# A change to a kernel

A Trainium2 kernel in raw Bass. Each change is traced through the code before it is run; then its result is given, and at the end why.

## The inputs

From the reference program:

~~~python
D_MODEL = 1024
BATCH = 1
SEQ = 512
DEPTH = 1
GMLP_GROUPS = 4
GMLP_GROUP_DIM = 128
GMLP_WIDTH = GMLP_GROUPS * GMLP_GROUP_DIM
CHUNK = 128
N_HEADS = 8
Q_RANK = 256
KV_RANK = 128
HEAD_V = 64
ATTN_WIDTH = N_HEADS * HEAD_V
IDX_HEADS = 4
IDX_DIM = 64
TOPK_MAX = 256
Q_BLOCK = 128
N_EXPERTS = 32
TOP_K = 4
D_EXPERT = 1024
SWIGLU_LIMIT = 7.0
SWIGLU_ALPHA = 1.702
MOE_BLOCK = 128
EPS = 1e-6
OFF_UV = 0
OFF_CQ = OFF_UV + 2 * GMLP_WIDTH
OFF_CKV = OFF_CQ + Q_RANK
OFF_KIDX = OFF_CKV + KV_RANK
OFF_WIDX = OFF_KIDX + IDX_DIM
OFF_GATE = OFF_WIDX + IDX_HEADS
IN_WIDTH = OFF_GATE + 2 * D_MODEL
kernel_name = "hybrid_gmlp_dsa_moe_block"
_drawn_inputs = setup_inputs
def setup_inputs(seed: int = 0) -> dict:
    key = jax.random.key(seed)
    ks = jax.random.split(key, 24)
    f32 = jnp.float32
    def nrm(k, shape, fan_in):
        return jax.random.normal(k, shape, f32) * (fan_in ** -0.5)
    def gain(k, n):
        return 1.0 + 0.1 * jax.random.normal(k, (n,), f32)
    return {
        "x": jax.random.normal(ks[0], (BATCH, SEQ, D_MODEL), f32),
        "norm1_g": gain(ks[1], D_MODEL),
        "w_in": nrm(ks[2], (D_MODEL, IN_WIDTH), D_MODEL),
        "q_lat_g": gain(ks[3], Q_RANK),
        "w_uq": nrm(ks[4], (Q_RANK, N_HEADS, KV_RANK), Q_RANK),
        "q_norm_g": gain(ks[5], KV_RANK),
        "kv_norm_g": gain(ks[6], KV_RANK),
        "w_uv": nrm(ks[7], (N_HEADS, KV_RANK, HEAD_V), KV_RANK),
        "w_q_idx": nrm(ks[8], (Q_RANK, IDX_HEADS, IDX_DIM), Q_RANK),
        "k_idx_g": gain(ks[9], IDX_DIM),
        "gmlp_v_g": gain(ks[10], GMLP_GROUP_DIM),
        "w_spatial": nrm(ks[11], (GMLP_GROUPS, CHUNK, CHUNK), CHUNK),
        "b_spatial": 1.0 + 0.1 * jax.random.normal(ks[12], (GMLP_GROUPS, CHUNK), f32),
        "w_proj_a": nrm(ks[13], (GMLP_WIDTH, D_MODEL), GMLP_WIDTH),
        "w_proj_b": nrm(ks[14], (ATTN_WIDTH, D_MODEL), ATTN_WIDTH),
        "w_out": nrm(ks[15], (D_MODEL, D_MODEL), D_MODEL),
        "norm2_g": gain(ks[16], D_MODEL),
        "w_router": nrm(ks[17], (D_MODEL, N_EXPERTS), D_MODEL),
        "b_router": 0.01 * jax.random.normal(ks[18], (N_EXPERTS,), f32),
        "w_exp1": nrm(ks[19], (N_EXPERTS, D_MODEL, 2 * D_EXPERT), D_MODEL),
        "b_exp1": 0.01 * jax.random.normal(ks[20], (N_EXPERTS, 2 * D_EXPERT), f32),
        "w_exp2": nrm(ks[21], (N_EXPERTS, D_EXPERT, D_MODEL), D_EXPERT),
        "b_exp2": 0.01 * jax.random.normal(ks[22], (N_EXPERTS, D_MODEL), f32),
    }
def setup_inputs(seed=0):
    import zlib
    import numpy as np
    out = dict(_drawn_inputs(seed))
    spreads = {}
    factors = {'b_exp1': 8.0, 'b_exp2': 8.0}
    for name, (base, spread) in spreads.items():
        noise = np.random.default_rng([zlib.crc32(name.encode()), seed]).standard_normal(out[name].shape)
        drawn = base * np.exp(spread * noise) if base else spread * noise
        out[name] = __import__('jax').numpy.asarray(drawn.astype(out[name].dtype))
    for name, factor in factors.items():
        out[name] = (out[name] * factor).astype(out[name].dtype)
    return out
~~~

## The kernel

This version passes the check below. Parts that the changes do not touch are left out, as marked.

~~~python
from contextlib import ExitStack
import concourse.bass as bass
from concourse import mybir
P = 128
D = 1024
S = 512
NT = S // P
KD = D // P
G = 4
H = 8
QR = 256
KVR = 128
# ... lines 13 to 16 left out
NE = 32
TK = 4
# ... lines 19 to 30 left out
UW = 2048
PER_E = 12
RAW = 6
# ... lines 34 to 59 left out
def build(nc, x, norm1_g, w_in, q_lat_g, w_uq, q_norm_g, kv_norm_g, w_uv, w_q_idx, k_idx_g,
          gmlp_v_g, w_spatial, b_spatial, w_proj_a, w_proj_b, w_out, norm2_g,
          w_router, b_router, w_exp1, b_exp1, w_exp2, b_exp2, out):
    xn2_rows = nc.dram_tensor("xn2_rows", (S, D), F32, kind="Internal").ap()
    pair_rows = nc.dram_tensor("pair_rows", (S * TK, D), F32, kind="Internal").ap()
    x_rows = x.rearrange("a (t p) d -> p (a t) d", p=P)
    out_rows = out.rearrange("a (t p) d -> p (a t) d", p=P)
    with ExitStack() as whole:
        def keep(name, shape, dt=F32):
            return whole.enter_context(nc.sbuf_tensor(name, shape, dt))
        def sem(name):
            return whole.enter_context(nc.semaphore(name))
        banks = [whole.enter_context(nc.psum_tensor(f"bank{i}", [P, 512], F32)) for i in range(8)]
        ring = keep("ring", [P, RAW, UW])
        x_sb = keep("x_sb", [P, NT, D])
        ident = keep("ident", [P, P])
        ones = keep("ones", [P, P])
        cols = keep("cols", [P, 21])
        wr_sb = keep("wr_sb", [P, KD, NE])
        br_sb = keep("br_sb", [P, NE])
        over_flag = keep("over_flag", [P, 1], I32)
        rows_sb = keep("rows_sb", [P, NT, D])
        gain2 = keep("gain2", [P, D])
        bias_mem = keep("bias_mem", [P, (2 * DE + D) // 2])
        table_mem = keep("table_mem", [P, NT * 4 * NEP + NEP + 2 * P + 2 * NE + 2 * NT])
        r_ss = keep("r_ss", [P, NT])
        tables = {}
        at = 0
        for name, n in (("tab", NT * 3 * NEP), ("rk", NT * NEP), ("eq", NEP), ("slot_iota", P), ("before", P),
                        ("counts", NE), ("e_iota", NE), ("token", NT), ("pair_row", NT)):
            tables[name] = table_mem[:, at:at + n]
            at += n
        tab = tables["tab"].rearrange("p (t c e) -> p t c e", t=NT, c=3)
        rk = tables["rk"].rearrange("p (t e) -> p t e", t=NT)
        bias = bias_mem[0:96, :].bitcast(BF16)
        eq = tables["eq"][0:96, :]
        slot_iota, counts = tables["slot_iota"], tables["counts"]
        rows_stored = sem("rows_stored")
        landed = [sem(f"landed{j}") for j in range(RAW)]
        N1, N2, QL, QN, VG, KI = 0, 8, 16, 18, 19, 20
        mixers(nc, sem, banks, ring, x_sb, ident, ones, cols, wr_sb, br_sb, landed, (N1, N2, QL, QN, VG, KI),
               w_exp1, x_rows, norm1_g, w_in, q_lat_g, w_uq, q_norm_g, kv_norm_g, w_uv,
               w_q_idx, k_idx_g, gmlp_v_g, w_spatial, b_spatial, w_proj_a, w_proj_b, w_out, norm2_g,
               w_router, b_router, rows_sb, gain2, bias_mem, bias, table_mem, tables, tab, rk, r_ss, xn2_rows,
               rows_stored, b_exp1, b_exp2)
# ... lines 105 to 114 stand in the diff
            further_blocks(nc, sem, banks, ring, ident, tab, rk, bias, eq, slot_iota, counts,
                           xn2_rows, pair_rows, w_exp1, w_exp2)
        combine(nc, sem, x_sb, pair_rows, out_rows)
def mixers(nc, sem, banks, ring, x_sb, ident, ones, cols, wr_sb, br_sb, landed, col_of,
           w_exp1, x_rows, norm1_g, w_in, q_lat_g, w_uq, q_norm_g, kv_norm_g, w_uv,
           w_q_idx, k_idx_g, gmlp_v_g, w_spatial, b_spatial, w_proj_a, w_proj_b, w_out, norm2_g,
           w_router, b_router, rows_sb, gain2, bias_mem, bias, table_mem, tables, tab, rk, r_ss, xn2_rows,
           rows_stored, b_exp1, b_exp2):
    N1, N2, QL, QN, VG, KI = col_of
    with ExitStack() as ctx:
        def sb(name, shape, dt=F32):
            return ctx.enter_context(nc.sbuf_tensor(name, shape, dt))
        more = sb("more_units", [P, 6, UW])
        xnT = sb("xnT", [P, KD, S])
        gaT = sb("gaT", [P, KD, S])
        uT = sb("uT", [P, G, S])
        v_sb = sb("v_sb", [P, NT, S])
        lat = sb("lat", [P, 2048])
        kv = sb("kv", [P, NT, KVR])
        wuv = sb("wuv", [P, H, P])
        ss = sb("ss", [P, 48])
        widx = sb("widx", [P, NT, IH])
        top8 = sb("top8", [P, 8])
        mx = sb("mx", [P, NT, H])
        den = sb("den", [P, NT, H])
        qs = sb("qs", [P, NT, H])
        gbT = rows_sb[:, :, :].rearrange("p a (b n) -> p (a b) n", b=2)
        cqT = gain2[:, :].rearrange("p (a n) -> p a n", a=2)
        bspat = bias_mem[:, 0:512].rearrange("p (g n) -> p g n", g=G)
        wsT = bias_mem[:, 512:1024].rearrange("p (g n) -> p g n", g=G)
        kvT = bias_mem[:, 1024:1536]
        kidxT = table_mem[0:ID, 0:S]
        kvg = table_mem[:, S:S + KVR]
        vecs = table_mem[0:21, S + KVR:S + KVR + P]
        lat_sb = lat[:, 0:NT * LAT].rearrange("p (t n) -> p t n", t=NT)
        qidxT = gbT[0:ID, 0:4, :]
        relu = gbT[:, 4:8, :]
        pT = x_sb[:, 0:2, :].rearrange("p a (b n) -> p (a b) n", b=2)
# ... lines 153 to 156 left out
        bfull = more[0:96, 0:2, :].rearrange("p a b -> p (a b)")[:, 0:2 * DE + D]
        ybT = uT
        def units(u, n):
            return ring[:, u:u + n, :] if u < RAW else more[:, u - RAW:u - RAW + n, :]
# ... lines 161 to 172 left out
        wpa = chunk(6, G * D).rearrange("p (k n) -> p k n", k=G)
        wpb = chunk(8, G * D).rearrange("p (k n) -> p k n", k=G)
# ... lines 175 to 243 left out
        block = ctx.enter_context(nc.Block())
        @block.sync
        def _(sp):
# ... lines 247 to 264 left out
            sp.dma_start(br_sb[:, :], b_router.rearrange("(a n) -> a n", a=1).to_broadcast([P, NE])
# ... lines 266 to 283 left out
            sp.dma_start(gain2[:, :], norm2_g.rearrange("(a n) -> a n", a=1).to_broadcast([P, D])
# ... lines 285 to 292 left out
            for j in (4, 5):
                sp.dma_start(ring[:, j, :], w_exp1[0, j * P:(j + 1) * P, :]).then_inc(landed[j], 16)
            sp.wait_ge(pa_ready, KD)
            for part in range(3):
                sp.dma_start(bfull[32 * part:32 * part + 32, 0:2 * DE], b_exp1).then_inc(x_again, 16)
                sp.dma_start(bfull[32 * part:32 * part + 32, 2 * DE:2 * DE + D], b_exp2).then_inc(x_again, 16)
# ... lines 299 to 304 left out
            for t in range(NT - 1):
                sp.wait_ge(r_scaled, t + 1)
                sp.dma_start(rows[:, t, :], rows_sb[:, t, :]).then_inc(rows_stored, 16)
            sp.wait_ge(x2_ready, 2 * NT)
            for j in (0, 1, 2, 3):
                sp.dma_start(ring[:, j, :], w_exp1[0, j * P:(j + 1) * P, :]).then_inc(landed[j], 16)
            sp.wait_ge(r_scaled, NT)
            sp.dma_start(rows[:, NT - 1, :], rows_sb[:, NT - 1, :]).then_inc(rows_stored, 16)
# ... lines 313 to 315 left out
        def _(pool):
            pool.memset(vecs[:, :], 0.0).then_inc(vecs_zeroed, 1)
            pool.memset(ident[:, :], 0.0).then_inc(consts_set, 1)
            pool.memset(ones[:, :], 1.0).then_inc(consts_set, 1)
            pool.wait_ge(consts_set, 2)
            pool.affine_select(out=ident[:, :], in_=ident[:, :], compare_op=ALU.not_equal, fill=1.0, base=0,
# ... lines 322 to 342 left out
            small = ((tables["e_iota"], [[1, NE]], 0, 0), (tables["slot_iota"], [[1, P]], 0, 0),
                     (tables["token"], [[P, NT]], -int(BIG), 1), (tables["pair_row"], [[TK * P, NT]], -int(BIG), TK))
# ... lines 345 to 347 left out
            pool.memset(tables["before"], 1.0).then_inc(pool_step, 1)
            pool.memset(tables["eq"], 0.0).then_inc(pool_step, 1)
            pool.memset(tab, 0.0).then_inc(pool_step, 1)
            pool.memset(rk, -1.0).then_inc(pool_step, 1)
            pool.wait_ge(pool_step, 8)
            pool.affine_select(out=tables["before"], in_=tables["before"], compare_op=ALU.is_gt, fill=0.0, base=0,
                               pattern=[[1, P]], channel_multiplier=-1).then_inc(pool_step, 1)
            for part in range(3):
                pool.wait_ge(pool_step, 9 + part)
                pool.affine_select(out=tables["eq"][0:96, :], in_=tables["eq"][0:96, :], compare_op=ALU.not_equal,
# ... lines 358 to 362 left out
            step(pool.tensor_copy(bias[:, :], bfull))
            for part in (1, 2):
                for r in range(part, 3):
                    rows = slice(32 * r, 32 * r + 32)
                    step(pool.tensor_tensor(bfull[rows, :], bfull[rows, :], bias[rows, :], ALU.subtract))
                    step(pool.tensor_copy(bias[rows, :], bfull[rows, :]))
        @block.scalar
        def _(act):
# ... lines 371 to 431 left out
            for i, (b, g) in enumerate(HALVES):
                n = (b + 1) * P
                for h in range(4):
                    hh = 4 * g + h
                    act.wait_ge(bias_set, i + 1)
                    act.activation(probs[i % 2][:, h, 0:n], probs[i % 2][:, h, 0:n], ACT.Exp,
                                   scale=qs[:, b, hh:hh + 1], bias=mx[:, b, hh:hh + 1],
# ... lines 439 to 454 left out
        def _(dve):
            step = Steps(dve, dve_step)
            def mean(dst, src, n, signal):
                dve.tensor_scalar(dst, src, 1.0 / n, EPS, ALU.mult, ALU.add).then_inc(signal, 1)
            dve.memset(wuv[:, :, :], 0.0).then_inc(wuv_zeroed, 1)
            dve.wait_ge(x_squared, NT)
            mean(ss[:, 12:16], ss[:, 12:16], D, x_root)
# ... lines 462 to 502 left out
            for n, b in enumerate(QBLOCKS):
                w = (b + 1) * P
                for h in range(IH):
# ... lines 506 to 509 left out
                    else:
                        ins = dve.scalar_tensor_tensor(acc, relu[:, h, 0:w], widx[:, b, h:h + 1], acc,
                                                       ALU.mult, ALU.add)
# ... lines 513 to 541 left out
            for g in range(G):
                dve.wait_ge(mix_ready, g + 1)
                mixed = banks[4 + g][:, :].rearrange("p (t n) -> p t n", t=NT)
                step(dve.scalar_tensor_tensor(mixed, mixed, cols[:, VG:VG + 1],
                                              bspat[:, g:g + 1, :].to_broadcast([P, NT, P]), ALU.mult, ALU.add))
# ... lines 547 to 553 left out
            for i, (b, g) in enumerate(HALVES):
# ... lines 555 to 557 left out
                for h in range(4):
                    hh = 4 * g + h
                    dve.wait_ge(s_ready, 4 * i + h + 1)
                    dve.tensor_tensor_reduce(probs[i % 2][:, h, 0:n], banks[h][:, 0:n], mask[:, b, 0:n], 1.0, TAKEN,
                                             ALU.add, ALU.max, mx[:, b, hh:hh + 1]).then_inc(s_masked, 1)
# ... lines 563 to 568 left out
            for c in range(KD):
                dve.wait_ge(pb_ready, c + 1)
                step(dve.tensor_tensor(gbT[:, c, :], gbT[:, c, :], banks[4 + c % 4][:, :], ALU.mult))
                dve.tensor_tensor(gaT[:, c, :], gaT[:, c, :], gbT[:, c, :], ALU.add).then_inc(merged, 1)
            for j in range(2 * NT):
# ... lines 574 to 576 left out
                dve.tensor_tensor(x_sb[:, t, 512 * n:512 * n + 512], x_sb[:, t, 512 * n:512 * n + 512],
                                  banks[j % 4][:, :], ALU.add).then_inc(x2_taken, 1)
# ... lines 579 to 581 left out
                mean(r_ss[:, t:t + 1], r_ss[:, t:t + 1], D, r_root)
# ... lines 583 to 591 left out
        def _(pe):
# ... lines 593 to 598 left out
            pe.transpose(banks[7][:, 0:21], vecs[:, :], ident[0:21, 0:21]).then_inc(colsT_ready, 1)
            for j in range(2 * NT):
# ... lines 601 to 604 left out
                for k in range(4):
                    last = pe.transpose(banks[j % 4][:, k * P:(k + 1) * P],
                                        x_sb[:, t, (4 * half + k) * P:(4 * half + k + 1) * P], ident[:, :])
# ... lines 608 to 615 left out
            for j in range(2):
                pe.wait_ge(lat_scaled, NT)
                for t in range(NT):
                    last = pe.transpose(banks[j][:, t * P:(t + 1) * P], lat_sb[:, t, j * P:(j + 1) * P], ident[:, :])
                last.then_inc(latT_ready, 1)
            pe.wait_ge(lat_scaled, 3 * NT)
            for t in range(NT):
                last = pe.transpose(banks[2][0:ID, t * P:(t + 1) * P], lat_sb[:, t, C_KI:C_KI + ID], ident[:, :])
            last.then_inc(latT_ready, 1)
            for t in range(NT):
                last = pe.transpose(banks[3][:, t * P:(t + 1) * P], kv[:, t, :], ident[:, :])
# ... lines 627 to 644 left out
            def query_squares(h):
# ... lines 646 to 648 left out
                for t in range(NT):
                    last = pe.matmul(banks[0][:, t * H + h:t * H + h + 1], qsq[:, h % 2, t * P:(t + 1) * P],
                                     ones[:, 0:1], start=True, stop=True)
# ... lines 652 to 663 left out
            for g in range(G):
                pe.transpose(banks[1][:, g * P:(g + 1) * P], wsp[:, g, :], ident[:, :]).then_inc(wsT_ready, 1)
# ... lines 666 to 711 left out
            def mix_values(i):
# ... lines 713 to 716 left out
                for kt in range(b + 1):
# ... lines 718 to 720 left out
                    for h in range(4):
                        last = pe.transpose(banks[4 + j % 2][:, h * P:(h + 1) * P],
                                            probs[i % 2][:, h, kt * P:(kt + 1) * P], ident[:, :])
# ... lines 724 to 735 left out
            pe.wait_ge(small_loaded, 16 * 11)
            for j in range(4):
                pe.wait_ge(s_masked, NT * H)
                pe.wait_ge(o_taken, len(HALVES))
                product(banks[j][:, :], [(wuv[:, 2 * j + a, :], oT[:, 2 * j + a, :]) for a in range(2)]
                        ).then_inc(yb_ready, 1)
            pe.wait_ge(pb_loaded, 16)
            pe.wait_ge(yb_taken, 4)
            for c in range(KD):
                if c >= 4:
                    pe.wait_ge(merged, c - 3)
                product(banks[4 + c % 4][:, :], [(wpb[:, k, c * P:(c + 1) * P], ybT[:, k, :]) for k in range(G)]
                        ).then_inc(pb_ready, 1)
            pe.wait_ge(out_w_loaded, 32)
            pe.wait_ge(merged, KD)
            def transposes(t):
                pe.wait_ge(r_scaled, t + 1)
                for half in range(2):
                    if t:
                        pe.wait_ge(r_T_taken, 2 * t + half - 1)
                    for k in range(4):
                        last = pe.transpose(banks[4 + half][:, k * P:(k + 1) * P],
                                            rows_sb[:, t, (4 * half + k) * P:(4 * half + k + 1) * P], ident[:, :])
                    last.then_inc(r_T_ready, 1)
            def route(t):
                pe.wait_ge(r_T_taken, 2 * t + 2)
                for k in range(KD):
                    last = pe.matmul(banks[6][:, t * NE:(t + 1) * NE], xn2T[:, k, t * P:(t + 1) * P], wr_sb[:, k, :],
                                     start=(k == 0), stop=(k == KD - 1))
                last.then_inc(route_ready, 1)
            for j in range(2 * NT):
                t, n = j // 2, j % 2
                if j >= 4:
                    pe.wait_ge(x2_taken, j - 3)
                product(banks[j % 4][:, :], [(gaT[:, k, t * P:(t + 1) * P], wout[:, k, 512 * n:512 * n + 512])
                                             for k in range(KD)]).then_inc(x2_ready, 1)
                if n == 0 and t >= 1:
                    transposes(t - 1)
                if n == 1 and t >= 1:
# ... lines 775 to 782 stand in the diff
        logits = sb("logits", [P, NT, NE])
        top = sb("top", [P, NT, 8])
        top_at = sb("top_at", [P, NT, 8], U32)
        top_col = sb("top_col", [P, NT, 8])
        gate = sb("gate", [P, NT, TK])
        gsum = sb("gsum", [P, NT])
# ... lines 789 to 794 stand in the diff
        r_step = sem("r_step")
        block = ctx.enter_context(nc.Block())
        @block.sync
        def _(sp):
# ... lines 799 to 804 stand in the diff
                                   ).then_inc(wl_set, 1)
        @block.scalar
        def _(act):
            act.wait_ge(landed[0], 16)
            act.activation(wh[:, 0, :], ring[:, 0, :], ACT.Copy).then_inc(wh_set, 1)
            act.wait_ge(top_set, 1)
            act.activation(gate[:, :, :], gate[:, :, :], ACT.Exp).then_inc(exp_set, 1)
            for i in range(1, AHEAD):
                act.wait_ge(landed[i], 16)
                act.activation(wh[:, i, :], ring[:, i, :], ACT.Copy).then_inc(wh_set, 1)
        @block.vector
        def _(dve):
            step = Steps(dve, r_step)
            def per_choice(a):
                return a.unsqueeze(3).to_broadcast([P, NT, a.shape[2], NE])
            def per_expert(a):
                return a.unsqueeze(2).to_broadcast([P, NT, NE])
            step(dve.tensor_tensor(logits[:, :, :], banks[6][:, 0:NT * NE].rearrange("p (t e) -> p t e", t=NT),
                                   br_sb[:, :].unsqueeze(1).to_broadcast([P, NT, NE]), ALU.add))
            for t in range(NT):
                ins = dve.max(top[:, t, :], logits[:, t, :])
            step(ins)
            dve.tensor_tensor(gate[:, :, :], top[:, :, 0:TK], top[:, :, 0:1].to_broadcast([P, NT, TK]), ALU.subtract
                              ).then_inc(top_set, 1)
            for t in range(NT):
                ins = dve.max_index(top_at[:, t, :], top[:, t, :], logits[:, t, :])
            step(ins)
            step(dve.tensor_copy(top_col[:, :, :], top_at[:, :, :]))
# ... lines 833 to 839 stand in the diff
            step(dve.reciprocal(gsum[:, :], gsum[:, :]))
            step(dve.tensor_tensor(gate[:, :, :], gate[:, :, :], gsum[:, :].unsqueeze(2).to_broadcast([P, NT, TK]),
                                   ALU.mult))
            step(dve.tensor_tensor(weighted[:, :, :, :], hot[:, :, :, :], per_choice(gate[:, :, :]), ALU.mult))
            dve.tensor_reduce(tab[:, :, 2, 0:NE], weighted[:, :, :, :].rearrange("p t k e -> p t e k"), AX.X, ALU.add)
            dve.tensor_tensor(tab[:, :, 0, 0:NE], routed[:, :, :], per_expert(tables["token"]), ALU.mult)
            step(dve.tensor_tensor(tab[:, :, 1, 0:NE], routed[:, :, :], per_expert(tables["pair_row"]), ALU.mult))
            for k in range(1, TK):
                step(dve.scalar_tensor_tensor(tab[:, :, 1, 0:NE], hot[:, :, k, :], float(k), tab[:, :, 1, 0:NE],
                                              ALU.mult, ALU.add))
            dve.wait_ge(rank_ready, 2)
            step(dve.scalar_tensor_tensor(rk[:, :, 0:NE], banks[4][:, 0:NT * NE].rearrange("p (t e) -> p t e", t=NT),
                                          1.0, routed[:, :, :], ALU.add, ALU.mult))
            step(dve.tensor_scalar(rk[:, :, 0:NE], rk[:, :, 0:NE], -1.0, None, ALU.add))
            step(dve.tensor_copy(counts, banks[5][:, 0:NE]))
            step(dve.tensor_reduce(over_f[:, :], counts, AX.X, ALU.max))
# ... lines 856 to 871 stand in the diff
            return ctx.enter_context(nc.sbuf_tensor(name, shape, dt))
        pick = sb("pick", [P, NT, P])
        sel_h = sb("sel_h", [96, P], BF16)
        sel_y = sb("sel_y", [96, P], BF16)
        row_in = sb("row_in", [P, 1], U32)
# ... lines 877 to 883 stand in the diff
        hu = sb("hu", [P, DE])
        sg = sb("sg", [P, DE])
# ... lines 886 to 893 stand in the diff
                                           in_offset=bass.IndirectOffsetOnAxis(ap=row_in[:, 0:1], axis=0),
                                           bounds_check=S - 1, oob_is_err=False)
        def scatter(pool):
            return pool.indirect_dma_start(out=pair_rows,
                                           out_offset=bass.IndirectOffsetOnAxis(ap=row_out[:, 0:1], axis=0),
# ... lines 899 to 905 stand in the diff
        xT_ready, xh_set, xl_set = sem("xgT_ready"), sem("xh_set"), sem("xl_set")
        selh_set, sely_set = sem("selh_set"), sem("sely_set")
        unit_used = sem("unit_used")
        hg_set, hu_set, hgu_set = sem("hg_set"), sem("hu_set"), sem("hgu_set")
        sig_done, act_set = sem("sig_done"), sem("act_set")
        aT_ready, ah_set, al_set = sem("aT_ready"), sem("ah_set"), sem("al_set")
        y_set, row_out_set = sem("y_set"), sem("row_out_set")
        FIRST = KD
        def number(e, i):
            return i if type(e) is int and e == 0 else e * PER_E + (i + FIRST - PER_E)
        def slot(i, turn0, n):
            return (i if turn0 else i + FIRST) % n
        block = ctx.enter_context(nc.Block())
        @block.sync
        def _(sp):
            def load(e, i, src, turn0=False):
                sp.wait_ge(wl_set, number(e, i) + (1 - RAW))
                q = slot(i, turn0, RAW)
                dst = ring[:, q, :]
                if src.shape[0] == P and len(src.shape) == 3:
                    dst = dst.rearrange("p (k n) -> p k n", k=2)
                sp.dma_start(dst, src).then_inc(landed[q], 16)
            def w1_rows(e, k):
                return w_exp1[bass.ds(e, 1), k * P:(k + 1) * P, :].rearrange("a p n -> (a p) n")
            def w2_rows(e, q):
                return w_exp2[bass.ds(e, 1), 2 * q * P:2 * (q + 1) * P, :].rearrange("a (k p) n -> p (a k) n", p=P)
            for k in range(RAW, KD):
                load(0, k, w1_rows(0, k), turn0=True)
            with sp.Fori(1, NE) as e:
                for k in range(KD):
                    load(e, k, w1_rows(e, k))
                for q in range(4):
                    load(e, KD + q, w2_rows(e - 1, q))
            for q in range(4):
# ... lines 940 to 949 stand in the diff
                    pool.wait_ge(xT_ready, 2 * e)
                gather(pool).then_inc(gathered, 16)
            with pool.Fori(1, NE) as e:
                pool.wait_ge(slots_taken, e + 3)
                pool.wait_ge(xT_ready, e * 2 + 4)
                carry_waits(pool, 0, gather_carried)
                gather(pool).then_inc(gathered, 16)
                pool.wait_ge(row_out_set, e)
                pool.wait_ge(y_set, e * 2)
                carry_waits(pool, 1, scatter_carried)
                scatter(pool).then_inc(scattered, 16)
            pool.wait_ge(row_out_set, NE)
            pool.wait_ge(y_set, 2 * NE)
            scatter(pool).then_inc(scattered, 16)
            pool.wait_ge(gathered, 16 * NEP)
            pool.wait_ge(scattered, 16 * NE)
        @block.scalar
        def _(act):
            def split_high(e, i, turn0=False):
                q, w = slot(i, turn0, RAW), slot(i, turn0, SPLIT)
                if turn0:
                    act.wait_ge(landed[q], 16 * (i // RAW + 1))
                    if i >= SPLIT:
                        act.wait_ge(unit_used, i + 1 - SPLIT)
                else:
                    act.wait_ge(landed[q], e * 32 + 16 * ((i + FIRST - PER_E) // RAW + 1))
                    act.wait_ge(unit_used, number(e, i) + (1 - SPLIT))
                act.activation(wh[:, w, :], ring[:, q, :], ACT.Copy).then_inc(wh_set, 1)
            def sigmoid(e):
                act.wait_ge(hg_set, e * 2 + 2)
                act.activation(sg[:, :], hg[:, :], ACT.Sigmoid, scale=ALPHA).then_inc(sig_done, 1)
            def upper_half(dst, half, ready, count, signal):
                act.wait_ge(ready, count)
                act.activation(dst[:, 4 * half:4 * half + 4, :].rearrange("p k q -> p (k q)"), banks[6 + half][:, :],
                               ACT.Copy).then_inc(signal, 1)
            def gated_rows(e):
                for n in range(2):
                    act.activation(y[:, 512 * n:512 * n + 512], banks[4 + n][:, :], ACT.Copy,
# ... lines 988 to 1017 left out
            gated_rows(NE - 1)
        @block.vector
        def _(dve):
            def pick_tokens(e):
                for t in range(NT):
                    last = dve.tensor_scalar(pick[:, t, :], slot_iota[:, :], rk[:, t, bass.ds(e, 1)], None,
                                             ALU.is_equal)
                last.then_inc(pick_set, 1)
            def take_slots(e):
                dve.tensor_scalar(dest[:, bass.ds(e, 1)], banks[7][:, 1:2], BIG, None, ALU.add)
                dve.tensor_copy(gates[:, bass.ds(e, 1)], banks[7][:, 2:3])
                dve.tensor_scalar(row_in[:, :], banks[7][:, 0:1], BIG, None, ALU.add).then_inc(slots_taken, 1)
            def split_low(e, i, turn0=False):
                q, w = slot(i, turn0, RAW), slot(i, turn0, SPLIT)
                dve.wait_ge(wh_set, number(e, i) + 1)
                dve.tensor_tensor(wl[:, w, :], ring[:, q, :], wh[:, w, :].bitcast(F32), ALU.subtract
                                  ).then_inc(wl_set, 1)
            def lower_half(dst, high, half, ready, count, signal):
                dve.wait_ge(ready, count)
                part = (slice(None), slice(4 * half, 4 * half + 4), slice(None))
                dve.tensor_tensor(dst[part].rearrange("p k q -> p (k q)"), banks[6 + half][:, :],
                                  high[part].bitcast(F32).rearrange("p k q -> p (k q)"), ALU.subtract
                                  ).then_inc(signal, 1)
            def select(sel, e, signal):
                dve.tensor_scalar(sel[:, :], onesb[:, :], eq[:, bass.ds(e, 1)], None, ALU.mult).then_inc(signal, 1)
            def clip_gate(e, h_ready):
                dve.wait_ge(unit_used, h_ready)
                for n in range(2):
                    dve.tensor_scalar(hg[:, 512 * n:512 * n + 512], banks[n][:, :], LIMIT, None, ALU.min
                                      ).then_inc(hg_set, 1)
            def clip_up():
                for n in range(2):
                    dve.tensor_scalar(hu[:, 512 * n:512 * n + 512], banks[2 + n][:, :], LIMIT, -LIMIT, ALU.min, ALU.max
                                      ).then_inc(hu_set, 1)
            def multiply(e):
                dve.wait_ge(hu_set, e * 2 + 2)
                dve.scalar_tensor_tensor(hu[:, :], hu[:, :], 1.0, hg[:, :], ALU.add, ALU.mult).then_inc(hgu_set, 1)
            def activate(e):
# ... lines 1056 to 1071 stand in the diff
            for i in range(AHEAD, KD):
                split_low(0, i, True)
            for i in range(AHEAD):
                split_low(1, i)
            clip_gate(0, KD)
            clip_up()
            dve.wait_ge(gathered, 32)
            dve.wait_ge(slots_ready, 3)
            take_slots(2)
            multiply(0)
            activate(0)
            select(sel_h, 1, selh_set)
            for half in range(2):
                lower_half(xl, xh, half, xh_set, half + 3, xl_set)
            def turn(e, first=False):
                for half in range(2):
                    lower_half(al, ah, half, ah_set, e * 2 + (half - 1), al_set)
                split_low(e, AHEAD)
                pick_tokens(e + 2)
                for i in range(AHEAD + 1, KD + AHEAD):
                    split_low(e, i)
                    if i == AHEAD + 3:
                        if not first:
                            dve.wait_ge(gather_carried, e - 1)
                            dve.wait_ge(scatter_carried, e - 1)
                            dve.wait_ge(scattered, e * 16 - 16)
                        dve.tensor_copy(row_out[:, :], dest[:, bass.ds(e - 1, 1)]).then_inc(row_out_set, 1)
                clip_gate(e, number(e, KD))
                clip_up()
                dve.wait_ge(gathered, e * 16 + 32)
                dve.wait_ge(slots_ready, e + 3)
                take_slots(e + 2)
                multiply(e)
                split_low(e, KD + AHEAD)
                activate(e)
                select(sel_h, e + 1, selh_set)
                for half in range(2):
                    lower_half(xl, xh, half, xh_set, e * 2 + (half + 3), xl_set)
# ... lines 1110 to 1122 left out
        def _(pe):
            def slots(e):
                pe.wait_ge(pick_set, e + 1)
                for t in range(NT):
                    last = pe.matmul(banks[7][:, 0:3], pick[:, t, :],
                                     tab[:, t, :, bass.ds(e, 1)].rearrange("p a b -> p (a b)"),
                                     start=(t == 0), stop=(t == NT - 1))
                last.then_inc(slots_ready, 1)
            def transpose_half(src, half, signal):
                for k in range(4):
                    last = pe.transpose(banks[6 + half][:, k * P:(k + 1) * P],
                                        src[:, (4 * half + k) * P:(4 * half + k + 1) * P], ident[:, :])
                last.then_inc(signal, 1)
            def start_with_bias(first, count, sel, at):
                for n in range(count):
                    pe.matmul(banks[first + n][:, :], sel[:, :], bias[:, at + 512 * n:at + 512 * n + 512],
                              start=True, stop=False)
            def three_products(bank, high, low, w, cols, stop):
                pe.matmul(bank, high, wh[:, w, cols], start=False, stop=False)
                pe.matmul(bank, high, wl[:, w, cols], start=False, stop=False)
                return pe.matmul(bank, low, wh[:, w, cols], start=False, stop=stop)
            def products_h(e, turn0=False):
# ... lines 1145 to 1147 left out
                for k in range(KD):
                    pe.wait_ge(wl_set, number(e, k) + 1)
# ... lines 1150 to 1153 left out
            def products_y(e, first, qs):
                for q in qs:
# ... lines 1156 to 1159 left out
                    pe.wait_ge(wl_set, number(e, first + q) + 1)
# ... lines 1161 to 1169 left out
            pe.wait_ge(gathered, 16)
            transpose_half(xg, 0, xT_ready)
            pe.wait_ge(slots_taken, 2)
            transpose_half(xg, 1, xT_ready)
            products_h(0, True)
            slots(2)
            pe.wait_ge(gathered, 32)
            transpose_half(xg, 0, xT_ready)
            pe.wait_ge(slots_taken, 3)
            transpose_half(xg, 1, xT_ready)
# ... lines 1180 to 1183 left out
            with pe.Fori(1, NE) as e:
# ... lines 1185 to 1188 left out
                pe.wait_ge(gathered, e * 16 + 32)
                transpose_half(xg, 0, xT_ready)
# ... lines 1191 to 1193 left out
                transpose_half(xg, 1, xT_ready)
# ... lines 1195 to 1201 left out
def further_blocks(nc, sem, banks, ring, ident, tab, rk, bias, eq, slot_iota, counts, xn2_rows, pair_rows, w_exp1, w_exp2):
    with ExitStack() as ctx:
        def sb(name, shape, dt=F32):
            return ctx.enter_context(nc.sbuf_tensor(name, shape, dt))
        others = sb("f_units", [P, PER_E - RAW, UW])
        def unit(u):
            return ring[:, u, :] if u < RAW else others[:, u - RAW, :]
# ... lines 1209 to 1214 left out
        xg = sb("f_xg", [P, D])
# ... lines 1216 to 1221 left out
        y = sb("f_y", [P, D])
        onesb = sb("f_onesb", [96, P], BF16)
# ... lines 1224 to 1241 left out
        zero = sb("f_zero", [P, 1])
        carried = sb("f_carry", [P, 2])
        block = ctx.enter_context(nc.Block())
# ... lines 1245 to 1259 left out
        def _(pool):
            pool.memset(xg[:, :], 0.0).then_inc(f_consts, 1)
            pool.memset(onesb[:, :], 1.0).then_inc(f_consts, 1)
            pool.memset(zero[:, :], 0.0).then_inc(f_consts, 1)
# ... lines 1264 to 1266 left out
            with pool.Fori(0, OVER) as j:
                pool.wait_ge(f_rows, j + 1)
                pool.tensor_tensor(carried[:, 0:1], zero[:, :], zero[:, :], ALU.add).then_inc(f_carried, 1)
                pool.indirect_dma_start(out=xg[:, :], out_offset=None, in_=xn2_rows,
# ... lines 1271 to 1273 left out
                pool.tensor_tensor(carried[:, 1:2], zero[:, :], zero[:, :], ALU.add).then_inc(f_carried, 1)
# ... lines 1275 to 1294 left out
        def _(dve):
            step = Steps(dve, f_step)
            for c in range(3):
                step(dve.tensor_scalar(more[:, c, :], counts[:, :], float(P * (c + 1)), None, ALU.is_gt))
            step(dve.tensor_reduce(extra[:, :], more[:, :, :].rearrange("p c e -> p e c"), AX.X, ALU.add))
            step(dve.tensor_copy(upto[:, :], extra[:, :]))
            here, there = upto, upto2
            for shift in (1, 2, 4, 8, 16):
                step(dve.tensor_copy(there[:, 0:shift], here[:, 0:shift]))
                step(dve.tensor_tensor(there[:, shift:NE], here[:, shift:NE], here[:, 0:NE - shift], ALU.add))
# ... lines 1305 to 1308 left out
            step(dve.tensor_reduce(whose[:, :], done[:, :, :], AX.X, ALU.add))
            for j in range(OVER):
                step(dve.tensor_tensor(done[:, j, :], done[:, j, :], extra[:, :], ALU.mult))
            step(dve.tensor_reduce(behind[:, :], done[:, :, :], AX.X, ALU.add))
            step(dve.tensor_tensor(first[:, :], number[:, :], behind[:, :], ALU.subtract))
            step(dve.tensor_scalar(first[:, :], first[:, :], 1.0, float(P), ALU.add, ALU.mult))
            step(dve.tensor_scalar(behind[:, :], whose[:, :], float(NE), BIG, ALU.is_ge, ALU.mult))
            step(dve.tensor_tensor(first[:, :], first[:, :], behind[:, :], ALU.add))
# ... lines 1317 to 1319 left out
            with dve.Fori(0, OVER) as j:
                step.enter(j, 5)
                e = expert_of(dve, j)
                step(dve.tensor_scalar(rank_here[:, :], rk[:, :, bass.ds(e, 1)].rearrange("p t a -> p (t a)"),
                                       first[:, bass.ds(j, 1)], None, ALU.subtract))
                for t in range(NT):
                    last = dve.tensor_scalar(pick[:, t, :], slot_iota[:, :], rank_here[:, t:t + 1], None,
                                             ALU.is_equal)
                step(last)
                dve.tensor_scalar(sel[:, :], onesb[:, :], eq[:, bass.ds(e, 1)], None, ALU.mult).then_inc(f_picked, 1)
                dve.wait_ge(f_slots, j + 1)
                dve.tensor_copy(gate[:, :], banks[7][:, 2:3])
                dve.tensor_scalar(row_out[:, :], banks[7][:, 1:2], BIG, None, ALU.add)
                dve.tensor_scalar(row_in[:, :], banks[7][:, 0:1], BIG, None, ALU.add).then_inc(f_rows, 1)
# ... lines 1334 to 1344 left out
                step(dve.scalar_tensor_tensor(hu[:, :], hu[:, :], 1.0, hg[:, :], ALU.add, ALU.mult))
# ... lines 1346 to 1351 left out
        def _(pe):
            pe.wait_ge(f_table, 1)
            with pe.Fori(0, OVER) as j:
                e = expert_of(pe, j)
                pe.wait_ge(f_picked, j + 1)
                for t in range(NT):
                    last = pe.matmul(banks[7][:, 0:3], pick[:, t, :],
                                     tab[:, t, :, bass.ds(e, 1)].rearrange("p a b -> p (a b)"),
# ... lines 1360 to 1363 left out
                for half in range(2):
                    for k in range(4):
                        last = pe.transpose(banks[6 + half][:, k * P:(k + 1) * P],
                                            xg[:, (4 * half + k) * P:(4 * half + k + 1) * P], ident[:, :])
# ... lines 1368 to 1370 left out
                for n in range(4):
                    pe.matmul(banks[n][:, :], sel[:, :], bias[:, 512 * n:512 * n + 512], start=True, stop=False)
# ... lines 1373 to 1377 left out
                for half in range(2):
                    for k in range(4):
                        last = pe.transpose(banks[6 + half][:, k * P:(k + 1) * P],
                                            act_sb[:, (4 * half + k) * P:(4 * half + k + 1) * P], ident[:, :])
                    last.then_inc(f_T, 1)
                pe.wait_ge(f_T_taken, j * 4 + 4)
                for n in range(2):
                    pe.matmul(banks[4 + n][:, :], sel[:, :], bias[:, 2 * DE + 512 * n:2 * DE + 512 * n + 512],
# ... lines 1386 to 1391 left out
def combine(nc, sem, x_sb, pair_rows, out_rows):
# ... lines 1393 to 1395 left out
    with nc.sbuf_tensor("pairs", [P, NT, TK * D], F32) as pairs, nc.Block() as block:
# ... lines 1397 to 1405 left out
        def _(dve):
            for t in range(NT):
                dve.wait_ge(pairs_loaded[t], 16)
                p = pairs[:, t, :]
                dve.tensor_tensor(p[:, 0:2 * D], p[:, 0:2 * D], p[:, 2 * D:4 * D], ALU.add).then_inc(summed, 1)
                dve.wait_ge(summed, 2 * t + 1)
                dve.tensor_tensor(p[:, 0:D], p[:, 0:D], p[:, D:2 * D], ALU.add).then_inc(summed, 1)
                dve.wait_ge(summed, 2 * t + 2)
                dve.tensor_tensor(x_sb[:, t, :], x_sb[:, t, :], p[:, 0:D], ALU.add).then_inc(x_summed, 1)
# ... lines 1415 to 1432 left out
~~~

## The check

Each version is built for the chip and then run in the instruction-level simulator with its race detector on. The run must end, and the outputs must be finite and agree with the reference within bounds. A version can fail by a data race, a semaphore race, a deadlock, NaN or inf, wrong values, a read of memory that it has not written, or a refusal by the build. The simulator fills memory that was never written with NaN and refuses most reads of bytes that still belong to an earlier tile.

## Change 1, to the kernel above

~~~diff
--- before.py
+++ after.py
@@ -105,10 +105,13 @@
         with ExitStack() as split:
             wh = split.enter_context(nc.sbuf_tensor("wh", [P, SPLIT, UW], F32R))
             wl = split.enter_context(nc.sbuf_tensor("wl", [P, SPLIT, UW], F32R))
+            xg = split.enter_context(nc.sbuf_tensor("xg", [P, D], F32))
+            onesb = split.enter_context(nc.sbuf_tensor("onesb", [96, P], BF16))
+            zero = split.enter_context(nc.sbuf_tensor("zero", [P, 1], F32))
             wh_set, wl_set = sem("wh_set"), sem("wl_set")
-            routing(nc, sem, banks, ring, wh, wl, landed, wh_set, wl_set, ones, br_sb, tables, tab, rk,
-                    counts, over_flag, rows_stored)
-            experts(nc, sem, banks, ring, wh, wl, wh_set, wl_set, ident, tab, rk, bias, eq, slot_iota, landed,
+            routing(nc, sem, banks, ring, wh, wl, landed, wh_set, wl_set, xg, onesb, zero, ones, br_sb, tables,
+                    tab, rk, counts, over_flag, rows_stored)
+            experts(nc, sem, banks, ring, wh, wl, wh_set, wl_set, xg, onesb, zero, ident, tab, rk, bias, eq, slot_iota, landed,
                     xn2_rows, pair_rows, w_exp1, w_exp2)
         beyond = nc.values_load(over_flag[0:1, 0:1], min_val=0, max_val=1)
         with nc.If(beyond > 0):
@@ -775,8 +778,8 @@
                     route(t - 1)
             transposes(NT - 1)
             route(NT - 1)
-def routing(nc, sem, banks, ring, wh, wl, landed, wh_set, wl_set, ones, br_sb, tables, tab, rk,
-            counts, over_flag, rows_stored):
+def routing(nc, sem, banks, ring, wh, wl, landed, wh_set, wl_set, xg, onesb, zero, ones, br_sb, tables,
+            tab, rk, counts, over_flag, rows_stored):
     with ExitStack() as ctx:
         def sb(name, shape, dt=F32):
             return ctx.enter_context(nc.sbuf_tensor(name, shape, dt))
@@ -789,6 +792,7 @@
         hot = sb("hot", [P, NT, TK, NE])
         weighted = sb("weighted", [P, NT, TK, NE])
         routed = sb("routed", [P, NT, NE])
+        earlier = sb("earlier", [P, NT + 1, NE])
         over_f = sb("over_f", [P, 1])
         top_set, exp_set = sem("top_set"), sem("exp_set")
         routed_set, rank_ready = sem("routed_set"), sem("rank_ready")
@@ -799,6 +803,9 @@
             sp.wait_ge(rows_stored, 16 * NT)
         @block.gpsimd
         def _(pool):
+            pool.memset(xg[:, :], 0.0)
+            pool.memset(onesb[:, :], 1.0)
+            pool.memset(zero[:, :], 0.0)
             for i in range(AHEAD):
                 pool.wait_ge(wh_set, i + 1)
                 pool.tensor_tensor(wl[:, i, :], ring[:, i, :], wh[:, i, :].bitcast(F32), ALU.subtract
@@ -833,7 +840,13 @@
             step(dve.tensor_tensor(hot[:, :, :, :],
                                    tables["e_iota"].unsqueeze(1).unsqueeze(1).to_broadcast([P, NT, TK, NE]),
                                    per_choice(top_col[:, :, 0:TK]), ALU.is_equal))
+            dve.memset(earlier[:, 0, :], 0.0)
             dve.tensor_reduce(routed[:, :, :], hot[:, :, :, :].rearrange("p t k e -> p t e k"), AX.X, ALU.add
+                              ).then_inc(routed_set, 1)
+            dve.wait_ge(routed_set, 1)
+            for t in range(NT - 1):
+                step(dve.tensor_tensor(earlier[:, t + 1, :], earlier[:, t, :], routed[:, t, :], ALU.add))
+            dve.tensor_tensor(earlier[:, NT, :], earlier[:, NT - 1, :], routed[:, NT - 1, :], ALU.add
                               ).then_inc(routed_set, 1)
             dve.wait_ge(exp_set, 1)
             step(dve.tensor_reduce(gsum[:, :], gate[:, :, :], AX.X, ALU.add))
@@ -856,16 +869,14 @@
             step(dve.tensor_scalar(over_flag[:, :], over_f[:, :], float(P), None, ALU.is_gt))
         @block.tensor
         def _(pe):
-            pe.wait_ge(routed_set, 1)
-            for t in range(NT):
-                for s in range(t + 1):
-                    last = pe.matmul(banks[4][:, t * NE:(t + 1) * NE], tables["before"] if s == t else ones[:, :],
-                                     routed[:, s, :], start=(s == 0), stop=(s == t))
-            last.then_inc(rank_ready, 1)
-            for t in range(NT):
-                last = pe.matmul(banks[5][:, 0:NE], ones[:, :], routed[:, t, :], start=(t == 0), stop=(t == NT - 1))
-            last.then_inc(rank_ready, 1)
-def experts(nc, sem, banks, ring, wh, wl, wh_set, wl_set, ident, tab, rk, bias, eq, slot_iota, landed,
+            pe.wait_ge(routed_set, 2)
+            pe.matmul(banks[4][:, 0:NT * NE], tables["before"], routed[:, :, :].rearrange("p t e -> p (t e)"),
+                      start=True, stop=False)
+            pe.matmul(banks[4][:, 0:NT * NE], ones[:, :], earlier[:, 0:NT, :].rearrange("p t e -> p (t e)"),
+                      start=False, stop=True).then_inc(rank_ready, 1)
+            pe.matmul(banks[5][:, 0:NE], ones[:, :], earlier[:, NT, :], start=True, stop=True
+                      ).then_inc(rank_ready, 1)
+def experts(nc, sem, banks, ring, wh, wl, wh_set, wl_set, xg, onesb, zero, ident, tab, rk, bias, eq, slot_iota, landed,
             xn2_rows, pair_rows, w_exp1, w_exp2):
     with ExitStack() as ctx:
         def sb(name, shape, dt=F32):
@@ -877,7 +888,6 @@
         row_out = sb("row_out", [P, 1], U32)
         dest = sb("dest", [P, NEP])
         gates = sb("gates", [P, NEP])
-        xg = sb("xg", [P, D])
         xh = sb("xh", [P, KD, P], F32R)
         xl = sb("xl", [P, KD, P], F32R)
         hg = sb("hg", [P, DE])
@@ -886,8 +896,6 @@
         ah = sb("ah", [P, KD, P], F32R)
         al = sb("al", [P, KD, P], F32R)
         y = sb("y", [P, D])
-        onesb = sb("onesb", [96, P], BF16)
-        zero = sb("zero", [P, 1])
         carried = sb("carried", [P, 2])
         def gather(pool):
             return pool.indirect_dma_start(out=xg[:, :], out_offset=None, in_=xn2_rows,
@@ -899,7 +907,6 @@
                                            in_=y[:, :], in_offset=None, bounds_check=S * TK - 1, oob_is_err=False)
         def carry_waits(pool, i, signal):
             pool.tensor_tensor(carried[:, i:i + 1], zero[:, :], zero[:, :], ALU.add).then_inc(signal, 1)
-        e_consts = sem("e_consts")
         gather_carried, scatter_carried = sem("gather_carried"), sem("scatter_carried")
         pick_set, slots_ready, slots_taken = sem("pick_set"), sem("slots_ready"), sem("slots_taken")
         gathered, scattered = sem("gathered"), sem("scattered")
@@ -940,10 +947,6 @@
                 load(NE, q, w2_rows(NE - 1, q))
         @block.gpsimd
         def _(pool):
-            pool.memset(xg[:, :], 0.0).then_inc(e_consts, 1)
-            pool.memset(onesb[:, :], 1.0).then_inc(e_consts, 1)
-            pool.memset(zero[:, :], 0.0).then_inc(e_consts, 1)
-            pool.wait_ge(e_consts, 3)
             for e in range(3):
                 pool.wait_ge(slots_taken, e + 1)
                 if e:
@@ -1056,16 +1059,15 @@
                 dve.wait_ge(hgu_set, e + 1)
                 dve.wait_ge(sig_done, e + 1)
                 dve.tensor_tensor(sg[:, :], hu[:, :], sg[:, :], ALU.mult).then_inc(act_set, 1)
-            dve.wait_ge(e_consts, 3)
             select(sel_h, 0, selh_set)
             select(sel_y, 0, sely_set)
-            for e in range(2):
-                if e:
-                    dve.wait_ge(gathered, 16 * e)
-                    dve.wait_ge(slots_ready, e)
-                pick_tokens(e)
-                dve.wait_ge(slots_ready, e + 1)
-                take_slots(e)
+            pick_tokens(0)
+            dve.wait_ge(slots_ready, 1)
+            take_slots(0)
+            pick_tokens(1)
+            dve.wait_ge(slots_ready, 2)
+            dve.wait_ge(gathered, 16)
+            take_slots(1)
             for half in range(2):
                 lower_half(xl, xh, half, xh_set, half + 1, xl_set)
             pick_tokens(2)
~~~

### Trace

1. The hunks, in order.
 - `build`: `xg` [P,1024], `onesb` [96,P] BF16 and `zero` [P,1] now sit in `split`, and both callees take them as arguments.
 - `routing` signature: three more parameters.
 - `routing` memory: new `earlier` [P,5,32].
 - `routing` pool: three memsets without increments, ahead of the `wl` loop.
 - `routing` vector: a memset of `earlier[:, 0, :]`, an increment of `routed_set`, a wait, a prefix sum over t, and a second increment.
 - `routing` tensor: `wait_ge(routed_set, 2)`, two matmuls into bank 4, one into bank 5.
 - `experts`: own `xg`, `onesb`, `zero`, `e_consts` and the pool memsets are gone.
 - `experts` vector: the `e_consts` wait is gone, and the two-trip loop is unrolled with its waits moved.

2. Arguments. The `routing` call passes `landed, wh_set, wl_set, xg, onesb, zero, ones, br_sb, tables, tab, rk, counts, over_flag, rows_stored`, and the definition has the same order. `experts` has `wl_set, xg, onesb, zero, ident, ...` on both sides. The printed uses of `e_consts` were the three memsets, the pool wait and the vector wait, all removed.

3. Space. `experts` holds the same tiles as before, since 4096 + 256 + 4 bytes only moved outward. `routing` grows by those bytes plus 5*32*4 = 640. Its own tiles are small: `hot` and `weighted` take 2048 bytes each. It frees them before `experts` allocates. Growth of about 5 KB in the lighter phase leaves the peak where it was.

4. Prefix sum by hand. `earlier[0]` = 0. Trip t=0 writes `earlier[1]` = r0, t=1 writes `earlier[2]` = r0+r1, t=2 writes `earlier[3]` = r0+r1+r2. The closing instruction writes `earlier[4]`, the full sum. Rows 0 to 4 are therefore all written, and the matmuls read 0:4 and 4.

5. Is the memset of `earlier[0]` visible to trip 0? It has no increment. The reduction after it increments `routed_set`, and `dve.wait_ge(routed_set, 1)` stands before the first add. The Trainium skill describes VectorE as strict FIFO and says a same-engine read-after-write needs a semaphore or an intervening operation. Here the reduction intervenes and its completion is awaited. The same wait covers `routed`.

6. Do the adds see each other? Each of the three is wrapped in `step`. The class body is not printed. However, `step(ins)` after the `max` loop is followed directly by an unwrapped `dve.tensor_tensor(gate..., top...)`, so `step` must itself wait. The closing add thus follows a completed `earlier[3]`, and its increment makes `routed_set` 2. Only this queue increments `routed_set`, to 1 and then 2; no other increment can meet either wait.

7. Ranks. The old form, for column block t, was the sum over s<t of ones·r_s plus before·r_t. The new first matmul gives before·r_t for all four blocks in 128 columns. The second adds ones·earlier[t], which is ones times the sum over s<t. The operands are small integers, so the sums are exact in fp32. Bank 5 gets ones·earlier[4], the counts. Output is 512 bytes per partition, inside one bank. The rearranged operands are contiguous.

8. PSUM flags. The `start=True` matmul clears bank 4's bits and overwrites columns 0:128; the `start=False` one covers the same columns and accumulates. No other group is open in bank 4. Vector reads banks 4 and 5 only after `rank_ready` 2, and that second increment is on the last matmul, which completes in order. Vector's use of bank 6 for logits is another bank.

9. Removed ordering: who makes `onesb`, `zero` and `xg` valid before use in `experts`? The memsets lie in the routing block, their readers in the next block. `select(sel_h, 0, ...)` reads `onesb` on vector with no wait in its own block. What orders it is the end of `nc.Block()`. Its inside is not printed, but the kernel depends on it elsewhere. Routing's first vector instruction reads bank 6, which the last PE instructions of mixers write, with no wait in its block. ScalarE also writes `wh` in memory released by mixers. Pool's memsets are also followed on its queue by `tensor_tensor` instructions that it must finish. On these lines the boundary orders them.

10. `xg` against the first gather: the memset writes zeros, and the gather writes the same bytes after `slots_taken` 1 and the block boundary. Rows that the bounds check skips keep zero. The memset itself starts after mixers ends, so tiles formerly at that address are done. The last DMAs printed there use `rows_sb` and `ring`, which are in `whole`.

11. Unrolled start, `pick`. `pick_tokens(0)` makes `pick_set` 1. PE's `slots(0)` reads `pick` and makes `slots_ready` 1; vector waits 1, then `take_slots(0)` reads bank 7 and raises `slots_taken` to 1. `pick_tokens(1)` overwrites `pick` only after that wait, so PE has finished reading. `slots(1)` overwrites bank 7 only after `pick_set` 2, which follows `take_slots(0)` in vector's order. Both hazards close.

12. Could `take_slots(1)` overwrite `row_in` under gather 0? `dve.wait_ge(gathered, 16)` stands directly before it. Gather 1 needs `slots_taken` 2, so its increments cannot help meet 16.

13. Could the new wait order deadlock? Waiting for `slots_ready` 2 needs `pick_set` 2, already issued. `gathered` 16 needs `slots_taken` 1, already given. PE's opening slot calls are in lines left out; the printed part then waits `gathered` 16, transposes half 0, waits `slots_taken` 2 and writes bank 7 in half 1, after vector's read. `pick_tokens(2)` follows `slots_ready` 2, so the third trip is safe too.

14. Weighing. No certain fault was found. The riskiest access is vector's read of `onesb` without `e_consts`; the block end between routing and experts closes it, and the prefix sum agrees with the old rank. The forecast is a pass, with the residual doubt on the boundary's treatment of memsets that carry no increment.

Verdict before the run: it passes the check (chance of passing: 88 in 100).

### Result

The version passed the check.

## Why change 1 passed

A near version failed with a data race:

~~~text
RaceCondition: Single-core race (core 0)
READ(earlier) without proper synchronization with prior op WRITE(earlier) which is DVE instruction #312, but this READ is only synchronized with DVE instructions through #311.
Prior Instruction I-2125 : DVE Memset out=[dt.float32@earlier_set:[[160, 128], [1, 32]]] mode=Const constant=0 
Current Instruction I-2127 : DVE TensorTensor wait:S[routed_set]>=1 out=[dt.float32@earlier_set+32:[[160, 128], [1, 32]]] in=[dt.float32@earlier_set:[[160, 128], [1, 32]], dt.float32@routed_set:[[128, 128], [1, 32]]] op=AluOpType.add  update:S[r_step]++1
~~~

From that version to this one:

~~~diff
--- before.py
+++ after.py
@@ -841,7 +841,7 @@
                                    tables["e_iota"].unsqueeze(1).unsqueeze(1).to_broadcast([P, NT, TK, NE]),
                                    per_choice(top_col[:, :, 0:TK]), ALU.is_equal))
+            dve.memset(earlier[:, 0, :], 0.0)
             dve.tensor_reduce(routed[:, :, :], hot[:, :, :, :].rearrange("p t k e -> p t e k"), AX.X, ALU.add
                               ).then_inc(routed_set, 1)
-            dve.memset(earlier[:, 0, :], 0.0)
             dve.wait_ge(routed_set, 1)
             for t in range(NT - 1):
~~~

The riskiest spot is the seed row of the new prefix sum. `dve.memset(earlier[:, 0, :], 0.0)` carries no increment, and the first trip of `for t in range(NT - 1)` reads `earlier[:, 0, :]`. Its cover is the next vector instruction: the `tensor_reduce` into `routed` does `.then_inc(routed_set, 1)`, and `dve.wait_ge(routed_set, 1)` stands before the first add. The memset was issued earlier on the same queue, so that increment vouches for it too.

The near version put the memset after the reduction. The message shows that: the memset is DVE instruction #312, and the add I-2127 with `wait:S[routed_set]>=1` is synchronized only through #311. The wait proved the reduction finished and said nothing of the memset behind it.

The deciding rule comes from the message: a wait on the increment of a vector compute instruction covers that instruction and the vector compute that its queue issued before, not what came later. The VectorE page agrees that an immediate same-engine read after a write is unsafe without a semaphore or an intervening operation.

The loop's adds are each wrapped in `step`, the closing add, which is not, increments `routed_set` for the tensor engine's wait of 2, and the removed `e_consts` ordering falls to the end of routing's block, whose code is not printed.

The trace in hindsight. The forecast was right. Step 5 decided it: it named the memset without an increment, the reduction after it and the awaited `routed_set`. Recounted: 4096 + 256 + 4 + 640 = 4996 bytes, matching "about 5 KB"; five rows of 32 give the 160 that the message prints; bank 4's output is 512 bytes. Step 14 ranked `onesb` above `earlier`, though the near version broke at `earlier`. Step 6 inferred `step` and step 9 the block end from surrounding code, since neither body is printed; step 13 rested on left-out slot calls. The pass settles those doubts for the simulator; a chip run is not run.

To carry over. When a vector write without its own increment relies on a neighbour's semaphore, check that it is issued before the instruction whose increment the reader awaits; after it, the wait does not cover it.
